# A change to a kernel

A Trainium2 kernel in Tile. Each change is traced through the code before it is run; then its result is given, and at the end why.

## The inputs

From the reference program:

~~~python
D_MODEL = 2048
BATCH = 1
SEQ = 256
DEPTH = 1
MIX_WIDTH = D_MODEL
ATTN_WIDTH = MIX_WIDTH // 2
SSM_WIDTH = MIX_WIDTH - ATTN_WIDTH
HEAD_DIM = 64
N_Q_HEADS = ATTN_WIDTH // HEAD_DIM
KV_RATIO = 8
N_KV_HEADS = N_Q_HEADS // KV_RATIO
KV_DIM = N_KV_HEADS * HEAD_DIM
WINDOW = 128
SSM_GROUP = 16
N_SSM_GROUPS = SSM_WIDTH // SSM_GROUP
STATE = 64
IN_COLS = ATTN_WIDTH + 2 * KV_DIM + SSM_WIDTH
D_FF = ((8 * D_MODEL // 3 + 255) // 256) * 256
CONV_WIDTH = 3
EPS = 1e-6
NEG = -1e30
kernel_name = "hybrid_swa_s5_convffn_sandwich_adaln"
_drawn_inputs = setup_inputs
def setup_inputs(seed: int = 0) -> dict:
    key = jax.random.key(seed)
    ks = jax.random.split(key, 32)
    nrm = jax.random.normal
    G, P, H = N_SSM_GROUPS, STATE, SSM_GROUP
    return {
        "x": nrm(ks[0], (BATCH, SEQ, D_MODEL), jnp.float32),
        "c": nrm(ks[1], (BATCH, D_MODEL), jnp.float32),
        "w_ada": nrm(ks[2], (DEPTH, D_MODEL, 6 * D_MODEL), jnp.float32) * (0.5 * D_MODEL ** -0.5),
        "b_ada": nrm(ks[3], (DEPTH, 6 * D_MODEL), jnp.float32) * 0.02,
        "g_pre_mix": 1.0 + 0.1 * nrm(ks[4], (DEPTH, D_MODEL), jnp.float32),
        "g_post_mix": 1.0 + 0.1 * nrm(ks[5], (DEPTH, D_MODEL), jnp.float32),
        "w_in": nrm(ks[6], (DEPTH, D_MODEL, IN_COLS), jnp.float32) * D_MODEL ** -0.5,
        "attn_sinks": nrm(ks[7], (DEPTH, N_Q_HEADS), jnp.float32),
        "lam_re": -0.5 + 0.01 * nrm(ks[8], (DEPTH, G, P), jnp.float32),
        "lam_im": jnp.pi * jnp.arange(P, dtype=jnp.float32)[None, None, :]
                  + 0.01 * nrm(ks[9], (DEPTH, G, P), jnp.float32),
        "log_step": jax.random.uniform(ks[10], (DEPTH, G), jnp.float32,
                                       minval=math.log(1e-3), maxval=math.log(1e-1)),
        "ssm_b_re": nrm(ks[11], (DEPTH, G, P, H), jnp.float32) * (2 * H) ** -0.5,
        "ssm_b_im": nrm(ks[12], (DEPTH, G, P, H), jnp.float32) * (2 * H) ** -0.5,
        "ssm_c_re": nrm(ks[13], (DEPTH, G, H, P), jnp.float32) * 0.5,
        "ssm_c_im": nrm(ks[14], (DEPTH, G, H, P), jnp.float32) * 0.5,
        "ssm_d": nrm(ks[15], (DEPTH, G, H), jnp.float32),
        "w_glu": nrm(ks[16], (DEPTH, SSM_WIDTH, SSM_WIDTH), jnp.float32) * SSM_WIDTH ** -0.5,
        "g_attn_out": 1.0 + 0.1 * nrm(ks[17], (DEPTH, ATTN_WIDTH), jnp.float32),
        "g_ssm_out": 1.0 + 0.1 * nrm(ks[18], (DEPTH, SSM_WIDTH), jnp.float32),
        "w_out": nrm(ks[19], (DEPTH, MIX_WIDTH, D_MODEL), jnp.float32) * MIX_WIDTH ** -0.5,
        "g_pre_ffn": 1.0 + 0.1 * nrm(ks[20], (DEPTH, D_MODEL), jnp.float32),
        "g_post_ffn": 1.0 + 0.1 * nrm(ks[21], (DEPTH, D_MODEL), jnp.float32),
        "w_up": nrm(ks[22], (DEPTH, D_MODEL, 2 * D_FF), jnp.float32) * D_MODEL ** -0.5,
        "conv_w": nrm(ks[23], (DEPTH, CONV_WIDTH, 2 * D_FF), jnp.float32) * CONV_WIDTH ** -0.5,
        "conv_b": nrm(ks[24], (DEPTH, 2 * D_FF), jnp.float32) * 0.01,
        "w_down": nrm(ks[25], (DEPTH, D_FF, D_MODEL), jnp.float32) * D_FF ** -0.5,
    }
def setup_inputs(seed=0):
    import zlib
    import numpy as np
    out = dict(_drawn_inputs(seed))
    spreads = {}
    factors = {'attn_sinks': 3.227, 'lam_re': 8.0, 'conv_b': 7.389}
    for name, (base, spread) in spreads.items():
        noise = np.random.default_rng([zlib.crc32(name.encode()), seed]).standard_normal(out[name].shape)
        drawn = base * np.exp(spread * noise) if base else spread * noise
        out[name] = __import__('jax').numpy.asarray(drawn.astype(out[name].dtype))
    for name, factor in factors.items():
        out[name] = (out[name] * factor).astype(out[name].dtype)
    return out
~~~

## The kernel

This version passes the check below.

~~~python
import math
from contextlib import ExitStack
import concourse.bass as bass
import concourse.tile as tile
from concourse import mybir
from concourse._compat import with_exitstack
F32 = mybir.dt.float32
F32R = mybir.dt.float32r
AF = mybir.ActivationFunctionType
ALU = mybir.AluOpType
AX = mybir.AxisListType
PSUM = bass.MemoryType.PSUM
DRAM = bass.MemoryType.DRAM
P = 128
D = 2048
KD = D // P
S = 256
FF = 5632
KF = FF // P
HD = 64
T = 8
NC = S // T
NQ = 32
SH = 16
EPS = 1e-6
NEG = -1e30
MAGIC = 12582912.0
TWO_PI = 2.0 * math.pi
TP1 = 6.28125
TP2 = 0.0019350051879882812
TP3 = TWO_PI - TP1 - TP2
SH_M, SC_M, GT_M, SH_F, SC_F, GT_F = range(6)
C1 = {}
_off = 0
for _n, _w in (("cT", 16), ("ident", 128), ("bT", 96), ("g_pre_mix", 16), ("g_pre_ffn", 16), ("g_post_ffn", 16),
               ("g_attn", 8), ("g_ssm", 8), ("sinks", 16), ("lam_re", 32), ("lam_im", 32), ("log_step", 32)):
    C1[_n] = (_off, _w)
    _off += _w
C1W = _off
def dap(ap, offset, dims):
    return bass.AP(tensor=ap.tensor, offset=ap.offset + offset, ap=[list(d) for d in dims])
@with_exitstack
def decoder_layer(ctx: ExitStack, tc: tile.TileContext, i, out, dbg=None, upto=99):
    nc = tc.nc
    ctx.enter_context(tc.manual_schedule(engines={mybir.EngineType.SP}))
    V, A, G, PE = nc.vector, nc.scalar, nc.gpsimd, nc.tensor
    const = ctx.enter_context(tc.tile_pool(name="const", bufs=1, reuse_waits="tile"))
    rawp = ctx.enter_context(tc.tile_pool(name="rawp", bufs=5, reuse_waits="tile"))
    keep = ctx.enter_context(tc.tile_pool(name="keep", bufs=1, reuse_waits="tile"))
    dram = ctx.enter_context(tc.tile_pool(name="dram", bufs=1, space=DRAM))
    psum = ctx.enter_context(tc.tile_pool(name="psum", bufs=1, space=PSUM))
    def bank(b, name):
        return psum.tile([P, 512], F32, tag=f"b{b}", name=name)
    cnt = [0]
    def raw(src, cols, name, q=None):
        cnt[0] += 1
        t = rawp.tile([P, 2048], F32, tag="raw", name=f"{name}_{cnt[0]}")
        (q or nc.sync).dma_start(t[:, :cols], src)
        return t
    def show(name, ap):
        if dbg is not None and name in dbg:
            nc.sync.dma_start(dbg[name], ap)
    c1 = const.tile([P, C1W], F32, name="c1")
    nc.sync.dma_start(c1, i["consts"])
    def col(name):
        o_, w_ = C1[name]
        return c1[:, o_:o_ + w_]
    ident = col("ident")
    x1 = keep.tile([P, 2, D], F32, tag="x", name="x1")
    nc.sync.dma_start(x1, i["x"])
    stat = const.tile([P, 64], F32, name="stat")
    neg_half = const.tile([P, 2], F32, name="neg_half")
    V.memset(neg_half, -0.5)
    ones = const.tile([P, P], F32, name="ones")
    V.memset(ones, 1.0)
    e_col = const.tile([P, NQ], F32, name="e_col")
    V.memset(e_col, math.e)
    csil = const.tile([P, KD], F32, name="csil")
    A.activation(csil, col("cT"), AF.Exp, scale=-1.0)
    V.tensor_scalar_add(csil, csil, 1.0)
    V.reciprocal(csil, csil)
    V.tensor_mul(csil, csil, col("cT"))
    cbc = keep.tile([P, D], F32, tag="cbc", name="cbc")
    def bcast_rows(src_cols, dst, b0):
        for n4 in range(4):
            ps = bank(b0 + n4 % 2, "ps_bc")
            for j in range(4):
                k = 4 * n4 + j
                PE.matmul(ps[:, j * P:(j + 1) * P], lhsT=src_cols[:, k:k + 1].to_broadcast([P, P]), rhs=ident,
                          start=True, stop=True)
            A.copy(dst[:, n4 * 512:(n4 + 1) * 512], ps)
    bcast_rows(csil, cbc, 6)
    ada = const.tile([P, 6 * KD], F32, name="ada")
    def ada_granule(vec, m):
        t = raw(i["w_ada"][vec, m], 2048, f"ada{vec}")
        V.tensor_tensor_reduce(t, t, cbc, 1.0, 0.0, ALU.mult, ALU.add,
                               accum_out=ada[:, vec * KD + m:vec * KD + m + 1])
    def acol(vec, m):
        return ada[:, vec * KD + m:vec * KD + m + 1]
    bp1 = const.tile([P, 6 * KD], F32, name="bp1")
    V.tensor_scalar_add(bp1, col("bT"), 1.0)
    shift = const.tile([P, 2, KD], F32, name="shift")
    scale = const.tile([P, 2, KD], F32, name="scale")
    def scale_col(which, vec, g, m):
        V.tensor_scalar(scale[:, which, m:m + 1], acol(vec, m), bp1[:, vec * KD + m:vec * KD + m + 1],
                        col(g)[:, m:m + 1], ALU.add, ALU.mult)
    def shift_col(which, vec, m):
        V.tensor_add(shift[:, which, m:m + 1], acol(vec, m), col("bT")[:, vec * KD + m:vec * KD + m + 1])
    def rstd_of(dst, sums, width, n):
        V.tensor_scalar(dst, sums, 1.0 / n, EPS, ALU.mult, ALU.add)
        G.tensor_tensor(dst, dst, neg_half[:, :width], ALU.pow)
    def act_affine(dst, src, s_, b_, *ops):
        A.activation(dst, src, AF.Identity, scale=s_, bias=b_)
    act = ctx.enter_context(tc.tile_pool(name="act", bufs=1, reuse_waits="tile"))
    s1 = ExitStack()
    p1 = s1.enter_context(tc.tile_pool(name="p1", bufs=1, reuse_waits="tile"))
    p2 = s1.enter_context(tc.tile_pool(name="p2", bufs=1, reuse_waits="tile"))
    hT = [act.tile([P, 8, S], F32, tag=f"A{j}", name=f"hT{j}") for j in range(2)]
    xn = p1.tile([P, 2, D], F32, tag="Z0", name="xn")
    for tt in range(2):
        A.activation(xn[:, tt], x1[:, tt], AF.Square, accum_out=stat[:, tt:tt + 1])
    rstd_of(stat[:, 2:4], stat[:, 0:2], 2, D)
    for tt in range(2):
        A.activation(xn[:, tt], x1[:, tt], AF.Copy, scale=stat[:, 2 + tt:3 + tt])
    for k in range(0, KD, 2):
        ps = bank(6 + (k // 2) % 2, "ps_xt")
        for kk in range(2):
            for tt in range(2):
                PE.transpose(ps[:, kk * S + tt * P:kk * S + (tt + 1) * P], xn[:, tt, (k + kk) * P:(k + kk + 1) * P], ident)
        A.copy(hT[k // 8][:, k % 8:k % 8 + 2].rearrange("p a b -> p (a b)"), ps)
    t1 = p1.tile([P, 4096], F32, tag="Z1", name="t1")
    t1o = [0]
    def tmp1(*dims):
        n = math.prod(dims)
        t = t1[:, t1o[0]:t1o[0] + n]
        t1o[0] += n
        if len(dims) > 1:
            names = "abcd"[:len(dims)]
            t = t.rearrange(f"p ({' '.join(names)}) -> p {' '.join(names)}", **dict(zip(names, dims)))
        return t
    b_in = tmp1(2, NQ, SH)
    G.dma_start(b_in, i["ssm_b"])
    b_re, b_im = b_in[:, 0], b_in[:, 1]
    lr, li = col("lam_re"), col("lam_im")
    dt, mag, ang, nn, rr, ab, sn, cs = (tmp1(NQ) for _ in range(8))
    G.tensor_tensor(dt, e_col, col("log_step"), ALU.pow)
    V.tensor_mul(mag, lr, dt)
    G.tensor_tensor(mag, e_col, mag, ALU.pow)
    V.tensor_mul(ang, li, dt)
    V.tensor_scalar(nn, ang, 1.0 / TWO_PI, MAGIC, ALU.mult, ALU.add)
    V.tensor_scalar_add(nn, nn, -MAGIC)
    V.scalar_tensor_tensor(rr, nn, -TP1, ang, ALU.mult, ALU.add)
    V.scalar_tensor_tensor(rr, nn, -TP2, rr, ALU.mult, ALU.add)
    V.scalar_tensor_tensor(rr, nn, -TP3, rr, ALU.mult, ALU.add)
    V.tensor_scalar(rr, rr, 3.1415925, -3.1415925, ALU.min, ALU.max)
    V.scalar_tensor_tensor(ab, rr, -1.0, rr, ALU.mult, ALU.max)
    half_pi = const.tile([P, 1], F32, name="half_pi")
    V.memset(half_pi, math.pi / 2)
    A.activation(sn, rr, AF.Sin)
    A.activation(cs, ab, AF.Sin, scale=-1.0, bias=half_pi)
    pw = [const.tile([P, NQ, T + 1], F32, name=f"pw{r}") for r in range(3)]
    V.memset(pw[0][:, :, 0:1], 1.0)
    V.memset(pw[1][:, :, 0:1], 0.0)
    V.tensor_mul(pw[0][:, :, 1], mag, cs)
    V.tensor_mul(pw[1][:, :, 1], mag, sn)
    ptmp = tmp1(NQ, 4)
    for n in (1, 2, 4):
        t = ptmp[:, :, :n]
        sr = pw[0][:, :, n:n + 1].to_broadcast([P, NQ, n])
        si = pw[1][:, :, n:n + 1].to_broadcast([P, NQ, n])
        zr, zi = (pw[r][:, :, 1:n + 1] for r in range(2))
        orr, oi = (pw[r][:, :, n + 1:2 * n + 1] for r in range(2))
        V.tensor_mul(orr, zr, sr)
        V.tensor_mul(t, zi, si)
        V.tensor_sub(orr, orr, t)
        V.tensor_mul(oi, zr, si)
        V.tensor_mul(t, zi, sr)
        V.tensor_add(oi, oi, t)
    V.tensor_scalar_mul(pw[2], pw[1], -1.0)
    rv = [tmp1(NQ, T) for r in range(2)]
    for j in range(T):
        for r in range(2):
            G.tensor_copy(rv[r][:, :, j], pw[r][:, :, T - j])
    den, t0, am1, fr, fi = (tmp1(NQ) for _ in range(5))
    a_re, a_im = pw[0][:, :, 1], pw[1][:, :, 1]
    V.tensor_mul(den, lr, lr)
    V.tensor_mul(t0, li, li)
    V.tensor_add(den, den, t0)
    V.reciprocal(den, den)
    V.tensor_scalar_add(am1, a_re, -1.0)
    V.tensor_mul(fr, am1, lr)
    V.tensor_mul(t0, a_im, li)
    V.tensor_add(fr, fr, t0)
    V.tensor_mul(fr, fr, den)
    V.tensor_mul(fi, a_im, lr)
    V.tensor_mul(t0, am1, li)
    V.tensor_sub(fi, fi, t0)
    V.tensor_mul(fi, fi, den)
    bb = p1.tile([P, 2, NQ, SH], F32, tag="bb", name="bb")
    btmp = tmp1(NQ, SH)
    frb = fr.unsqueeze(2).to_broadcast([P, NQ, SH])
    fib = fi.unsqueeze(2).to_broadcast([P, NQ, SH])
    V.tensor_mul(bb[:, 0], b_re, frb)
    V.tensor_mul(btmp, b_im, fib)
    V.tensor_sub(bb[:, 0], bb[:, 0], btmp)
    V.tensor_mul(bb[:, 1], b_im, frb)
    V.tensor_mul(btmp, b_re, fib)
    V.tensor_add(bb[:, 1], bb[:, 1], btmp)
    QN = 4
    def cmul(dst, p_re, p_im, m_re, m_im, op, tmp):
        V.tensor_mul(dst, p_re, m_re)
        V.tensor_mul(tmp, p_im, m_im)
        V.tensor_tensor(dst, dst, tmp, op)
    def bp(t):
        return t.unsqueeze(3).to_broadcast([P, QN, T, SH])
    def bm(t):
        return t.unsqueeze(2).to_broadcast([P, QN, T, SH])
    W = p1.tile([P, NQ, 2, P], F32, tag="WM", name="W")
    tmp = tmp1(QN, T, SH)
    def w_chunk(qc):
        qs = slice(qc * QN, (qc + 1) * QN)
        wt = act.tile([P, 2, QN, T, SH], F32, tag=f"B{qc % 2}", name=f"wt{qc}")
        rr_, ri_ = rv[0][:, qs], rv[1][:, qs]
        br_, bi_ = bb[:, 0, qs], bb[:, 1, qs]
        cmul(wt[:, 0], bp(rr_), bp(ri_), bm(br_), bm(bi_), ALU.subtract, tmp)
        cmul(wt[:, 1], bp(rr_), bp(ri_), bm(bi_), bm(br_), ALU.add, tmp)
        for q2 in range(QN // 2):
            ps = bank(7, "ps_wt")
            for qq in range(2):
                for r in range(2):
                    PE.transpose(ps[:, (qq * 2 + r) * P:(qq * 2 + r + 1) * P],
                                 wt[:, r, q2 * 2 + qq].rearrange("p a b -> p (a b)"), ident)
            q = qc * QN + q2 * 2
            A.copy(W[:, q:q + 2].rearrange("p a b c -> p (a b c)"), ps)
    czd = p2.tile([P, 2048], F32, tag="X", name="czd")
    c_in = czd[:, 0:1024].rearrange("p (a b c) -> p a b c", a=2, b=NQ)
    ztmp = czd[:, 1152:1664].rearrange("p (a b c) -> p a b c", a=QN, b=T)
    G.dma_start(c_in, i["ssm_c"])
    Z = []
    def z_chunk(qc):
        if qc == 0:
            Z.extend(p1.tile([P, NQ, T, SH], F32, tag=f"Z{r}", name=f"Z{r}") for r in range(2))
        qs = slice(qc * QN, (qc + 1) * QN)
        pr, pi, pn = (pw[r][:, qs, :T] for r in range(3))
        cr_, ci_ = c_in[:, 0, qs], c_in[:, 1, qs]
        cmul(Z[0][:, qs], bp(pr), bp(pi), bm(cr_), bm(ci_), ALU.subtract, ztmp)
        cmul(Z[1][:, qs], bp(pn), bp(pr), bm(cr_), bm(ci_), ALU.subtract, ztmp)
    W_AT = (2, 3, 4, 6, 7, 8, 9, 10)
    Z_AT = (11, 12, 14, 15)
    accA = [bank(b, f"accA{b}") for b in range(7)]
    for k in range(KD):
        hk = hT[k // 8][:, k % 8]
        with tc.high_priority():
            ada_granule(SC_M, k)
            ada_granule(SH_M, k)
            wt = raw(i["w_in_a"][k], 1792, "win")
            scale_col(0, SC_M, "g_pre_mix", k)
            shift_col(0, SH_M, k)
            A.activation(hk, hk, AF.Identity, scale=scale[:, 0, k:k + 1], bias=shift[:, 0, k:k + 1])
        for ct in range(14):
            PE.matmul(accA[ct // 2][:, (ct % 2) * S:(ct % 2 + 1) * S], lhsT=wt[:, ct * P:(ct + 1) * P], rhs=hk,
                      start=(k == 0 and ct % 2 == 0), stop=(k == KD - 1), skip_group_check=True)
        if k in W_AT:
            w_chunk(W_AT.index(k))
        if k in Z_AT:
            z_chunk(Z_AT.index(k))
    wb, rw = {}, {}
    def ld_winb(k4):
        wb[k4] = raw(i["w_in_b"][k4], 2048, "winb")
    def ld_row(n):
        rw[n] = raw(i["w_row"][n // KD, n % KD], 2048, "wrow")
    accB = []
    def mm_winb(k4):
        if k4 == 0:
            accB.extend(bank(b, f"accB{b}") for b in range(2))
        wt = wb.pop(k4)
        for kk in range(4):
            k = 4 * k4 + kk
            for ct in range(4):
                PE.matmul(accB[ct // 2][:, (ct % 2) * S:(ct % 2 + 1) * S], lhsT=wt[:, kk * 512 + ct * P:kk * 512 + (ct + 1) * P],
                          rhs=hT[k // 8][:, k % 8], start=(k == 0 and ct % 2 == 0), stop=(k == KD - 1), skip_group_check=True)
    cpad = const.tile([P, KD, 32], F32, name="cpad")
    G.memset(cpad, 0.0)
    G.tensor_copy(cpad[:, :, 0], csil)
    g1r = const.tile([P, 512], F32, name="g1r")
    rowps = []
    def mm_row(n):
        with tc.high_priority():
            mm_row_(n)
    def mm_row_(n):
        k = n % KD
        if k == 0:
            rowps.append(bank(4, "rowps"))
        t = rw.pop(n)
        ps = rowps[-1]
        for j in range(4):
            PE.matmul(ps[32 * j:32 * j + 32, :], lhsT=cpad[:, k], rhs=t[:, j * 512:(j + 1) * 512], start=(k == 0),
                      stop=(k == KD - 1), tile_position=(0, 32 * j), skip_group_check=True)
        if n == 2 * KD - 1:
            s2r = rawp.tile([P, 2048], F32, tag="raw", name="s2r")
            A.copy(s2r[:, :512], ps)
            pc = bank(4, "ps_s2")
            for j in range(4):
                PE.matmul(pc[:, j * 4:j * 4 + 4], lhsT=s2r[:, j * P:(j + 1) * P], rhs=ident[:, 0:P:32], start=True, stop=True)
            V.tensor_copy(ada[:, SC_F * KD:(SC_F + 1) * KD].rearrange("p (a b) -> p b a", a=4),
                          pc[:, :KD].rearrange("p (b a) -> p b a", b=4))
        elif k == KD - 1:
            A.copy(g1r, ps)
    ld_winb(0)
    ld_winb(1)
    uT = act.tile([P, 8, T, NC], F32, tag="B0", name="uT")
    ud = dram.tile([8, T, SH, 8, NC], F32, name="ud")
    U = act.tile([P, 64, NC], F32, tag="B1", name="U")
    for b in range(4):
        (A.copy if b % 2 == 0 else V.tensor_copy)(
            uT[:, 2 * b:2 * b + 2], accA[b].rearrange("p (m c j) -> p m j c", m=2, j=T))
        for m in (2 * b, 2 * b + 1):
            nc.sync.dma_start(ud[m].rearrange("j h g c -> (h g) j c"), uT[:, m])
    for b in range(4):
        nc.sync.dma_start(U[:, 16 * b:16 * b + 16].rearrange("p (m g) c -> p m (g c)", m=2),
                          ud[2 * b:2 * b + 2].rearrange("m j h g c -> (j h) m (g c)"))
    ld_winb(2)
    ld_winb(3)
    for n in range(10):
        ld_row(n)
    kT = p2.tile([P, S], F32, name="kT")
    vT = p2.tile([P, S], F32, name="vT")
    A.copy(kT, accA[4][:, :S])
    A.copy(vT, accA[4][:, S:])
    vtok = p2.tile([P, 2, P], F32, name="vtok")
    ps = bank(7, "ps_vt")
    for tt in range(2):
        PE.transpose(ps[:, tt * P:(tt + 1) * P], vT[:, tt * P:(tt + 1) * P], ident)
    A.copy(vtok.rearrange("p a b -> p (a b)"), ps[:, :2 * P])
    for qc in range(len(Z_AT), 8):
        z_chunk(qc)
    Vs = p2.tile([P, NQ, 2, NC], F32, tag="V", name="Vs")
    for vb in range(4):
        ps = bank((7, 2, 3, 7)[vb], "ps_v")
        for q8 in range(8):
            q = vb * 8 + q8
            for r in range(2):
                o_ = (q8 * 2 + r) * NC
                for g2 in range(2):
                    PE.matmul(ps[g2 * HD:(g2 + 1) * HD, o_:o_ + NC], lhsT=W[:, q, r, g2 * HD:(g2 + 1) * HD],
                              rhs=U[:, 2 * q + g2], start=True, stop=True, tile_position=(0, HD * g2),
                              skip_group_check=True)
        A.copy(Vs[:, vb * 8:vb * 8 + 8].rearrange("p q r c -> p (q r c)"), ps)
    X = p2.tile([P, NQ, 2, NC], F32, tag="X", name="X")
    V.memset(X[:, :, :, 0:1], 0.0)
    V.tensor_copy(X[:, :, :, 1], Vs[:, :, :, 0])
    a8 = p2.tile([P, 2, NQ, 2], F32, name="a8")
    for r in range(2):
        G.tensor_copy(a8[:, 0, :, r], pw[0][:, :, T])
        G.tensor_copy(a8[:, 1, :, r], pw[2 - r][:, :, T])
    st1 = p2.tile([P, NQ, 2], F32, name="st1")
    st2 = p2.tile([P, NQ, 2], F32, name="st2")
    def scan(c0, c1):
        for c in range(c0, c1):
            V.tensor_mul(st1, X[:, :, :, c], a8[:, 0])
            V.tensor_mul(st2, X[:, :, ::-1, c], a8[:, 1])
            V.tensor_add(st1, st1, Vs[:, :, :, c])
            V.tensor_add(X[:, :, :, c + 1], st1, st2)
    bd = act.tile([P, 2, NQ, 2 * SH], F32, tag="B0", name="bd")
    dd = p2.tile([P, T, SH], F32, name="dd")
    G.dma_start(dd, i["d_diag"])
    G.memset(bd, 0.0)
    for g2 in range(2):
        A.copy(bd[g2 * HD:(g2 + 1) * HD, :, :, g2 * SH:(g2 + 1) * SH], bb[g2 * HD:(g2 + 1) * HD])
    kd = p1.tile([P, T, P], F32, tag="bb", name="kd")
    def k_half(half):
        ps = bank((2, 3)[half], "ps_k")
        for q8 in range(4):
            for r in range(2):
                for q4 in range(4):
                    q = (half * 4 + q8) * 4 + q4
                    PE.matmul(ps[q4 * 32:(q4 + 1) * 32, q8 * P:(q8 + 1) * P], lhsT=bd[:, r, q],
                              rhs=Z[r][:, q].rearrange("p a b -> p (a b)"), start=(r == 0), stop=(r == 1),
                              tile_position=(0, 32 * q4), skip_group_check=True)
        hs = slice(half * 4, half * 4 + 4)
        A.copy(kd[:, hs].rearrange("p a b -> p (a b)"), ps)
        V.tensor_add(kd[:, hs, :SH], kd[:, hs, :SH], dd[:, hs])
    M = p1.tile([P, 64, P], F32, tag="WM", name="M")
    for n in range(4):
        G.memset(M[:, n * 16:n * 16 + 16], 0.0)
    scan(1, NC - 1)
    for n in range(10):
        mm_row(n)
    mm_winb(0)
    mm_winb(1)
    k_half(0)
    k_half(1)
    kdd = dram.tile([T, P, P], F32, name="kdd")
    nc.sync.dma_start(kdd.rearrange("a p b -> p a b"), kd)
    mm_winb(2)
    mm_winb(3)
    for n in range(10, 12):
        ld_row(n)
        mm_row(n)
    for ii in range(T):
        nc.sync.dma_start(M[ii * SH:(ii + 1) * SH, :, ii * SH:],
                          dap(kdd, 0, [[P, SH], [SH * P, 64], [1, P - ii * SH]]))
    qT = act.tile([P, 8, S], F32, tag="A0", name="qT")
    for b, src in enumerate((accA[5], accA[6], accB[0], accB[1])):
        (V.tensor_copy if b % 2 else A.copy)(qT[:, 2 * b:2 * b + 2].rearrange("p a b -> p (a b)"), src)
    X2 = [p2.tile([P, NQ // 2, 2, 2, NC], F32, tag="V", name="X2a"), act.tile([P, NQ // 2, 2, 2, NC], F32, tag="B0", name="X2b")]
    for half in range(2):
        G.memset(X2[half], 0.0)
        for g2 in range(2):
            rows = slice(g2 * HD, (g2 + 1) * HD)
            A.copy(X2[half][rows, :, :, g2], X[rows, half * 16:half * 16 + 16])
    zy = p2.tile([P, 2, T, 8, SH], F32, tag="X", name="zy")
    for yb in range(4):
        ps = bank((7, 3)[yb % 2], "ps_y")
        for n4 in range(4):
            n = yb * 4 + n4
            cs_ = slice(n4 * P, (n4 + 1) * P)
            for g4 in range(4):
                PE.matmul(ps[32 * g4:32 * g4 + 32, cs_], lhsT=U[:, 4 * n + g4], rhs=M[:, 4 * n + g4], start=True, stop=False,
                          tile_position=(0, 32 * g4), skip_group_check=True)
            for r in range(2):
                for q2 in range(2):
                    q = 2 * n + q2
                    PE.matmul(ps[HD * q2:HD * q2 + HD, cs_], lhsT=X2[q // 16][:, q % 16, r].rearrange("p a b -> p (a b)"),
                              rhs=Z[r][:, q].rearrange("p a b -> p (a b)"), start=False, stop=(r == 1),
                              tile_position=(0, HD * q2), skip_group_check=True)
        n8 = (yb % 2) * 4
        A.activation(zy[:, yb // 2, :, n8:n8 + 4].rearrange("p j n h -> p n j h"),
                     ps.rearrange("p (n j h) -> p n j h", n=4, j=T), AF.Gelu_apprx_tanh)
    zT = act.tile([P, 2, 4, NC, T], F32, tag="B1", name="zT")
    def z_part(n):
        ps = bank((7, 3)[n % 2], "ps_z")
        for jj in range(4):
            PE.transpose(ps[:, jj * P:(jj + 1) * P], zy[:, n // 2, (n % 2) * 4 + jj].rearrange("p a b -> p (a b)"), ident)
        for jj in range(4):
            (A.copy if jj % 2 else V.tensor_copy)(
                zT[:, n // 2, :, :, (n % 2) * 4 + jj], ps[:, jj * P:(jj + 1) * P].rearrange("p (a b) -> p a b", a=4))
    mask = p2.tile([P, 3 * P], F32, name="mask")
    G.dma_start(mask, i["mask"])
    ast = p2.tile([P, 16, 6], F32, name="ast")
    prob = {}
    pso = {}
    def att_scores(n):
        hp, h2 = n // 2, n % 2
        hd = hp + 8 * h2
        rows = slice(h2 * HD, (h2 + 1) * HD)
        pss = bank(h2, "ps_s")
        PE.matmul(pss[:, :P], lhsT=qT[rows, hp, :P], rhs=kT[rows, :P], start=True, stop=True)
        PE.matmul(pss[:, P:3 * P], lhsT=qT[rows, hp, P:], rhs=kT[rows, :], start=True, stop=True)
        s_ = p2.tile([P, 3 * P], F32, tag="s", name="s_", bufs=4)
        V.scalar_tensor_tensor(s_, pss[:, :3 * P], HD ** -0.5, mask, ALU.mult, ALU.add)
        st = ast[:, hd]
        sink = col("sinks")[:, hd:hd + 1]
        V.reduce_max(st[:, 0:1], s_[:, :P], axis=AX.X)
        V.reduce_max(st[:, 1:2], s_[:, P:], axis=AX.X)
        V.tensor_scalar(st[:, 0:2], st[:, 0:2], sink, -1.0, ALU.max, ALU.mult)
        A.activation(s_[:, :P], s_[:, :P], AF.Exp, bias=st[:, 0:1], accum_out=st[:, 2:3])
        A.activation(s_[:, P:], s_[:, P:], AF.Exp, bias=st[:, 1:2], accum_out=st[:, 3:4])
        A.activation(st[:, 4:6], st[:, 0:2], AF.Exp, bias=sink)
        V.tensor_add(st[:, 2:4], st[:, 2:4], st[:, 4:6])
        V.reciprocal(st[:, 2:4], st[:, 2:4])
        V.tensor_scalar_mul(s_[:, :P], s_[:, :P], st[:, 2:3])
        V.tensor_scalar_mul(s_[:, P:], s_[:, P:], st[:, 3:4])
        prob[n] = s_
    def att_values(n):
        hp, h2 = n // 2, n % 2
        rows = slice(h2 * HD, (h2 + 1) * HD)
        s_ = prob.pop(n)
        psp = bank((2, 5)[h2], "ps_p")
        for b in range(3):
            PE.transpose(psp[:, b * P:(b + 1) * P], s_[:, b * P:(b + 1) * P], ident)
        pT = p2.tile([P, 3 * P], F32, tag="pT", name="pT", bufs=2)
        A.copy(pT, psp[:, :3 * P])
        if h2 == 0:
            pso[hp] = bank(6, "ps_o")
        cp = dict(tile_position=(0, h2 * HD), skip_group_check=True)
        o = pso[hp]
        PE.matmul(o[rows, :P], lhsT=vtok[:, 0, rows], rhs=pT[:, :P], start=True, stop=True, **cp)
        PE.matmul(o[rows, P:S], lhsT=vtok[:, 0, rows], rhs=pT[:, P:2 * P], start=True, stop=False, **cp)
        PE.matmul(o[rows, P:S], lhsT=vtok[:, 1, rows], rhs=pT[:, 2 * P:], start=False, stop=True, **cp)
        if h2 == 1:
            A.copy(qT[:, hp], pso.pop(hp)[:, :S])
    wg_ = []
    LAG = 2
    for n in range(16 + LAG):
        if n < 16:
            att_scores(n)
        if n >= LAG:
            att_values(n - LAG)
        if n in (8, 9, 10, 11):
            z_part(n - 8)
        for m in (2 * n, 2 * n + 1):
            if m + 12 < 32:
                ld_row(m + 12)
                mm_row(m + 12)
            if m + 12 in (25, 27, 29, 31):
                wg_.append(raw(i["w_glu"][len(wg_)], 2048, "wglu"))
    att = qT
    def split(hi, lo, src):
        A.copy(hi, src)
        V.tensor_sub(lo, src, hi.bitcast(F32))
    def rms_rows(pools, ps, name):
        ms, r0, t = (p_.tile([P, S], F32, tag=tag, bufs=bufs, name=f"rms_{name}") for p_, tag, bufs in pools)
        V.tensor_scalar(ms, ps, 1.0 / 1024, EPS, ALU.mult, ALU.add)
        A.activation(r0, ms, AF.Sqrt)
        V.reciprocal(r0, r0)
        V.tensor_mul(t, r0, r0)
        V.tensor_mul(t, t, ms)
        V.tensor_scalar(t, t, -0.5, 1.5, ALU.mult, ALU.add)
        V.tensor_mul(r0, r0, t)
        return r0
    s1.close()
    s2 = ExitStack()
    hilo = [s2.enter_context(tc.tile_pool(name="hilo", bufs=4, reuse_waits="tile"))]
    def hl(src, name, cols=1024):
        h = hilo[0].tile([P, 1024], F32R, tag="hi", name=f"h_{name}")
        l = hilo[0].tile([P, 1024], F32R, tag="lo", name=f"l_{name}")
        split(h[:, :cols], l[:, :cols], src)
        return h, l
    p3 = s2.enter_context(tc.tile_pool(name="p3", bufs=1, reuse_waits="tile"))
    zh = p3.tile([P, 8, S], F32R, name="zh")
    zl = p3.tile([P, 8, S], F32R, name="zl")
    zf = zT.rearrange("p n m c j -> p (n m) (c j)")
    for m in range(0, 8, 2):
        split(zh[:, m:m + 2], zl[:, m:m + 2], zf[:, m:m + 2])
    psq = bank(5, "psq_a")
    for m in range(8):
        sq = p3.tile([P, S], F32, tag="sq", name="sqa", bufs=2)
        A.activation(sq, att[:, m], AF.Square)
        PE.matmul(psq[:, :S], lhsT=ones, rhs=sq, start=(m == 0), stop=(m == 7))
    r_att = rms_rows(((p3, "rms0", 1), (p3, "rms1", 1), (p3, "rms2", 1)), psq[:, :S], "att")
    mh = [None, None]
    ml = [None, None]
    mh[0] = act.tile([P, 8, S], F32R, tag="A1", name="mh0")
    ml[0] = act.tile([P, 8, S], F32R, tag="B0", name="ml0")
    for m in range(8):
        V.scalar_tensor_tensor(att[:, m], att[:, m], col("g_attn")[:, m:m + 1], r_att, ALU.mult, ALU.mult)
        if m % 4 == 3:
            sl = slice(m - 3, m + 1)
            split(mh[0][:, sl], ml[0][:, sl], att[:, sl])
    ssm = p3.tile([P, 8, S], F32, name="ssm")
    psq = bank(7, "psq_s")
    for c2 in range(4):
        wg = wg_[c2]
        for cc in range(2):
            ct = 2 * c2 + cc
            wh, wl = hl(wg[:, cc * 1024:(cc + 1) * 1024], "glu")
            ps = bank(ct % 4, "ps_g")
            n = 0
            for k in range(8):
                for l_, r_ in ((wh, zh), (wh, zl), (wl, zh)):
                    PE.matmul(ps[:, :S], lhsT=l_[:, k * P:(k + 1) * P], rhs=r_[:, k], start=(n == 0), stop=(n == 23))
                    n += 1
            sg = p3.tile([P, S], F32, tag="sg", name="sg", bufs=2)
            A.activation(sg, ps[:, :S], AF.Sigmoid)
            V.tensor_mul(ssm[:, ct], sg, zf[:, ct])
            sq = p3.tile([P, S], F32, tag="sq", name="sqs", bufs=2)
            A.activation(sq, ssm[:, ct], AF.Square)
            PE.matmul(psq[:, :S], lhsT=ones, rhs=sq, start=(ct == 0), stop=(ct == 7), skip_group_check=True)
    bg = raw(i["bg_row"], 1024, "bg")
    V.scalar_tensor_tensor(g1r, g1r, 1.0, bg[:, :512], ALU.add, ALU.add)
    V.tensor_mul(g1r, g1r, bg[:, 512:1024])
    G1 = p3.tile([P, D], F32, name="G1")
    for j in range(4):
        ps = bank(4 + j % 2, "ps_g1")
        PE.matmul(ps, lhsT=ident[:, 32 * j:32 * j + 1].to_broadcast([P, P]), rhs=g1r, start=True, stop=True)
        A.copy(G1[:, j * 512:(j + 1) * 512], ps)
    r_ssm = rms_rows(((p3, "rms0", 1), (p3, "rms3", 1), (p3, "rms2", 1)), psq[:, :S], "ssm")
    mh[1] = act.tile([P, 8, S], F32R, tag="A0", name="mh1")
    ml[1] = act.tile([P, 8, S], F32R, tag="B1", name="ml1")
    for m in range(8):
        V.scalar_tensor_tensor(ssm[:, m], ssm[:, m], col("g_ssm")[:, m:m + 1], r_ssm, ALU.mult, ALU.mult)
        if m % 2:
            split(mh[1][:, m - 1:m + 1], ml[1][:, m - 1:m + 1], ssm[:, m - 1:m + 1])
    show("mh0", mh[0].bitcast(F32))
    show("mh1", mh[1].bitcast(F32))
    def proj_tokens(acc, kk, nk, hi, lo, wh, wl, half, tts=(0, 1)):
        for tt in tts:
            tk = slice(tt * P, (tt + 1) * P)
            for a_, b_, first, last in ((hi, wh, True, False), (hi, wl, False, False), (lo, wh, False, True)):
                for n2 in range(2):
                    PE.matmul(acc[tt * 4 + half * 2 + n2], lhsT=a_[:, tk], rhs=b_[:, n2 * 512:(n2 + 1) * 512],
                              start=(kk == 0 and first), stop=(kk == nk - 1 and last))
    TAIL = 2
    acc = [bank(b, f"mix{b}") for b in range(8)]
    held = []
    for k in range(KD):
        wo = raw(i["w_out"][k], 2048, "wout")
        for half in range(2):
            wh, wl = hl(wo[:, half * 1024:(half + 1) * 1024], "wout")
            args = (acc, k, KD, mh[k // 8][:, k % 8], ml[k // 8][:, k % 8], wh, wl, half)
            if k < KD - TAIL:
                proj_tokens(*args)
            else:
                held.append(args)
        ada_granule(SH_F, k)
        shift_col(1, SH_F, k)
    for k in range(KD):
        scale_col(1, SC_F, "g_pre_ffn", k)
    for tt in range(2):
        for args in held:
            proj_tokens(*args, tts=(tt,))
    def finish_rows(pool, tt, acc, Gr, dst, o):
        cnt[0] += 1
        prod = rawp.tile([P, D], F32, tag="raw", name=f"prod_{cnt[0]}")
        for n in range(4):
            sl = slice(n * 512, (n + 1) * 512)
            junk = pool.tile([P, 512], F32, tag="junk", name="junk", bufs=1)
            A.activation(junk, acc[tt * 4 + n], AF.Square, accum_out=stat[:, o + n:o + n + 1])
            V.tensor_mul(prod[:, sl], acc[tt * 4 + n], Gr[:, sl])
        V.reduce_sum(stat[:, o + 4:o + 5], stat[:, o:o + 4], axis=AX.X)
        rstd_of(stat[:, o + 5:o + 6], stat[:, o + 4:o + 5], 1, D)
        for n in range(4):
            sl = slice(n * 512, (n + 1) * 512)
            V.scalar_tensor_tensor(dst[:, tt, sl], prod[:, sl], stat[:, o + 5:o + 6], x1[:, tt, sl], ALU.mult, ALU.add)
    hx = [(0, "A1"), (1, "A0")], [(0, "B0"), (1, "B1")]
    h2h = [act.tile([P, 8, S], F32R, tag=t, name=f"h2h{t}") for t in ("A1", "A0")]
    h2l = [act.tile([P, 8, S], F32R, tag=t, name=f"h2l{t}") for t in ("B0", "B1")]
    for tt in range(2):
        finish_rows(p3, tt, acc, G1, x1, 8 + 16 * tt)
        o = 16 + 16 * tt
        for n in range(4):
            junk = p3.tile([P, 512], F32, tag="junk", name="junk", bufs=1)
            A.activation(junk, x1[:, tt, n * 512:(n + 1) * 512], AF.Square, accum_out=stat[:, o + n:o + n + 1])
        V.reduce_sum(stat[:, o + 4:o + 5], stat[:, o:o + 4], axis=AX.X)
        rstd_of(stat[:, o + 5:o + 6], stat[:, o + 4:o + 5], 1, D)
        diag = p3.tile([P, P], F32, tag="diag", name="diag", bufs=2)
        V.tensor_scalar_mul(diag, ident, stat[:, o + 5:o + 6])
        for k4 in range(4):
            ps = bank(tt * 4 + k4, "ps_x2")
            for kk in range(4):
                k = k4 * 4 + kk
                PE.matmul(ps[:, kk * P:(kk + 1) * P], lhsT=x1[:, tt, k * P:(k + 1) * P], rhs=diag, start=True, stop=True)
            hf = p3.tile([P, 4, P], F32, tag="hf", name="hf", bufs=2)
            for kk in range(4):
                k = k4 * 4 + kk
                (V.tensor_scalar if kk % 2 else act_affine)(hf[:, kk], ps[:, kk * P:(kk + 1) * P], scale[:, 1, k:k + 1],
                                                            shift[:, 1, k:k + 1], ALU.mult, ALU.add)
            ks = slice((k4 * 4) % 8, (k4 * 4) % 8 + 4)
            tk = slice(tt * P, (tt + 1) * P)
            split(h2h[k4 // 2][:, ks, tk], h2l[k4 // 2][:, ks, tk], hf)
    show("x1", x1)
    show("h2", h2h[0].bitcast(F32))
    s2.close()
    if upto <= 3:
        return
    hilo[0] = ctx.enter_context(tc.tile_pool(name="hilo2", bufs=4, reuse_waits="tile"))
    p4 = ctx.enter_context(tc.tile_pool(name="p4", bufs=1, reuse_waits="tile"))
    ffa = p4.tile([P, KF, S], F32, name="ffa")
    cw = p4.tile([P, 2, KF, 4], F32, name="cw")
    G.dma_start(cw, i["conv"])
    def up_tile(f, vg):
        wu = raw(i["w_up"][f, vg], 2048, "wup")
        ps = bank((2 * f + vg) % 6, "ps_u")
        n = 0
        for half in range(2):
            wh, wl = hl(wu[:, half * 1024:(half + 1) * 1024], "wup")
            for k in range(8):
                for l_, r_ in ((wh, h2h), (wh, h2l), (wl, h2h)):
                    PE.matmul(ps[:, :S], lhsT=l_[:, k * P:(k + 1) * P], rhs=r_[half][:, k], start=(n == 0), stop=(n == 47))
                    n += 1
        w_ = cw[:, vg, f]
        y = p4.tile([P, S], F32, tag=f"y{vg}", name=f"y{vg}", bufs=2)
        A.activation(y, ps[:, :S], AF.Identity, scale=w_[:, 2:3], bias=w_[:, 3:4])
        V.scalar_tensor_tensor(y[:, 1:], ps[:, :S - 1], w_[:, 1:2], y[:, 1:], ALU.mult, ALU.add)
        V.scalar_tensor_tensor(y[:, 2:], ps[:, :S - 2], w_[:, 0:1], y[:, 2:], ALU.mult, ALU.add)
        return y
    for f in range(KF):
        yv = up_tile(f, 0)
        yg = up_tile(f, 1)
        A.activation(yg, yg, AF.Gelu_apprx_tanh)
        V.tensor_mul(ffa[:, f], yg, yv)
        if 4 <= f < 4 + KD:
            ada_granule(GT_F, f - 4)
    show("ffa", ffa)
    if upto <= 4:
        return
    g2c = p4.tile([P, KD], F32, name="g2c")
    V.tensor_add(g2c, ada[:, GT_F * KD:], bp1[:, GT_F * KD:])
    V.tensor_mul(g2c, g2c, col("g_post_ffn"))
    G2 = p4.tile([P, D], F32, name="G2")
    bcast_rows(g2c, G2, 6)
    acc = [bank(b, f"dn{b}") for b in range(8)]
    held = []
    for f in range(KF):
        wd = raw(i["w_down"][f], 2048, "wdn")
        fh = p4.tile([P, S], F32R, tag="fh", name="fh", bufs=3)
        fl = p4.tile([P, S], F32R, tag="fl", name="fl", bufs=3)
        split(fh, fl, ffa[:, f])
        for half in range(2):
            wh, wl = hl(wd[:, half * 1024:(half + 1) * 1024], "wdn")
            args = (acc, f, KF, fh, fl, wh, wl, half)
            if f < KF - TAIL:
                proj_tokens(*args)
            else:
                held.append(args)
    for tt in range(2):
        for args in held:
            proj_tokens(*args, tts=(tt,))
        finish_rows(p4, tt, acc, G2, x1, 48 + 8 * tt)
        nc.sync.dma_start(out[tt * P:(tt + 1) * P], x1[:, tt])
def _layout(x, c, w_ada, b_ada, g_pre_mix, g_post_mix, w_in, attn_sinks, lam_re, lam_im, log_step, ssm_b_re, ssm_b_im,
            ssm_c_re, ssm_c_im, ssm_d, w_glu, g_attn_out, g_ssm_out, w_out, g_pre_ffn, g_post_ffn, w_up, conv_w, conv_b,
            w_down):
    import numpy as np
    a = {}
    f32 = np.float32
    def cols(v):
        return v.reshape(-1, P).T
    def state(v):
        return v.reshape(NQ, 2, HD).transpose(1, 2, 0).reshape(P, NQ)
    pair = np.concatenate([np.concatenate([np.arange(HD) + h * HD for h in (m, m + 8)]) for m in range(8)])
    feat = np.arange(1024).reshape(8, 8, SH).transpose(0, 2, 1).reshape(-1)
    zfeat = (np.arange(2)[:, None, None, None] * 32 + np.arange(4)[None, :, None, None]
             + np.arange(8)[None, None, :, None] * 4) * SH + np.arange(SH)
    zfeat = zfeat.reshape(-1)
    parts = {
        "cT": cols(c[0]), "ident": np.eye(P, dtype=f32), "bT": cols(b_ada[0]), "g_pre_mix": cols(g_pre_mix[0]),
        "g_pre_ffn": cols(g_pre_ffn[0]), "g_post_ffn": cols(g_post_ffn[0]), "g_attn": cols(g_attn_out[0][pair]),
        "g_ssm": cols(g_ssm_out[0][zfeat]), "sinks": np.broadcast_to(attn_sinks[0][None], (P, 16)),
        "lam_re": state(lam_re[0]), "lam_im": state(lam_im[0]),
        "log_step": state(np.broadcast_to(log_step[0][:, None], (64, HD))),
    }
    a["consts"] = np.concatenate([parts[n] for n in C1], axis=1)
    a["x"] = x[0].reshape(2, P, D).transpose(1, 0, 2)
    a["w_ada"] = w_ada[0].T.reshape(6, KD, P, D)
    w = w_in[0]
    wq, wk, wv, wu = w[:, :1024][:, pair], w[:, 1024:1152], w[:, 1152:1280], w[:, 1280:]
    wu = wu[:, feat]
    a["w_in_a"] = np.concatenate([wu, wk, wv, wq[:, :512]], axis=1).reshape(KD, P, 1792)
    def state4(v):
        return v.reshape(NQ, 2, HD, SH).transpose(1, 2, 0, 3).reshape(P, 1, NQ, SH)
    a["ssm_b"] = np.concatenate([state4(v) for v in (ssm_b_re[0], ssm_b_im[0])], axis=1)
    a["ssm_c"] = np.concatenate([state4(v.transpose(0, 2, 1)) for v in (ssm_c_re[0], ssm_c_im[0])], axis=1)
    d = np.zeros((64, SH, SH), f32)
    d[:, np.arange(SH), np.arange(SH)] = ssm_d[0]
    a["d_diag"] = d.reshape(T, P, SH).transpose(1, 0, 2)
    a["w_in_b"] = wq[:, 512:].reshape(4, 4, P, 512).transpose(0, 2, 1, 3).reshape(4, P, 2048)
    qi, kj = np.arange(P)[:, None], np.arange(P)[None, :]
    own, prev = np.where(kj <= qi, 0.0, NEG), np.where(kj > qi, 0.0, NEG)
    a["mask"] = np.concatenate([own, prev, own], axis=1).astype(f32)
    a["w_row"] = w_ada[0].reshape(KD, P, 6, D).transpose(2, 0, 1, 3)[[GT_M, SC_F]]
    bg = np.zeros((P, 2, 512), f32)
    bg[::32, 0] = b_ada[0][2 * D:3 * D].reshape(4, 512)
    bg[::32, 1] = g_post_mix[0].reshape(4, 512)
    a["bg_row"] = bg.reshape(P, 1024)
    wg = w_glu[0][zfeat][:, zfeat]
    a["w_glu"] = wg.reshape(8, P, 4, 2, P).transpose(2, 1, 3, 0, 4).reshape(4, P, 2048)
    rows = np.concatenate([pair, 1024 + zfeat])
    a["w_out"] = w_out[0][rows].reshape(KD, P, D)
    a["w_up"] = w_up[0].reshape(KD, P, 2, KF, P).transpose(3, 2, 1, 0, 4).reshape(KF, 2, P, 2048)
    cv = np.concatenate([conv_w[0], conv_b], axis=0)
    a["conv"] = cv.reshape(4, 2, KF, P).transpose(3, 1, 2, 0)
    a["w_down"] = w_down[0].reshape(KF, P, D)
    return {k: np.ascontiguousarray(v) for k, v in a.items()}
def kernel(**inputs):
    import concourse.bacc as bacc
    import numpy as np
    from concourse.bass_utils import run_bass_kernel_spmd
    nc = bacc.Bacc("TRN2", target_bir_lowering=False, num_devices=1)
    arrays, args = {}, {}
    for name, a in _layout(**{k: np.asarray(v) for k, v in inputs.items()}).items():
        arrays[f"in_{name}_dram"] = a
        args[name] = nc.dram_tensor(f"in_{name}_dram", a.shape, mybir.dt.from_np(a.dtype), kind="ExternalInput").ap()
    out = nc.dram_tensor("out_0_dram", (S, D), F32, kind="ExternalOutput").ap()
    with tile.TileContext(nc, schedule_with_timeline_sim=True) as tc:
        decoder_layer(tc, args, out)
    r = run_bass_kernel_spmd(nc, [arrays], core_ids=[0])
    return r.results[0]["out_0_dram"].reshape(1, S, D)
~~~

## The check

Each version is built for the chip and then run in the instruction-level simulator with its race detector on. The run must end, and the outputs must be finite and agree with the reference within bounds. A version can fail by a data race, a semaphore race, a deadlock, NaN or inf, wrong values, a read of memory that it has not written, or a refusal by the build. The simulator fills memory that was never written with NaN and refuses most reads of bytes that still belong to an earlier tile. Tile gives a tile its slot at its first write; tiles of one tag take their slots in the order in which the code first writes them, while other ready work may be reordered; a deadlock over slots is found when the kernel is built.

## Change 1, to the kernel above

~~~diff
--- before.py
+++ after.py
@@ -71,8 +71,10 @@
     stat = const.tile([P, 64], F32, name="stat")
     neg_half = const.tile([P, 2], F32, name="neg_half")
     V.memset(neg_half, -0.5)
-    ones = const.tile([P, P], F32, name="ones")
+    ones = const.tile([P, 32], F32, name="ones")
     V.memset(ones, 1.0)
+    ones32 = const.tile([P, P], F32, name="ones32")
+    V.memset(ones32, 1.0 / 32)
     e_col = const.tile([P, NQ], F32, name="e_col")
     V.memset(e_col, math.e)
     csil = const.tile([P, KD], F32, name="csil")
@@ -499,6 +501,14 @@
     def split(hi, lo, src):
         A.copy(hi, src)
         V.tensor_sub(lo, src, hi.bitcast(F32))
+    def sum_part(ps, sq, m):
+        j = m % 4
+        PE.matmul(ps[32 * j:32 * j + 32, S:], lhsT=ones[:, :32], rhs=sq, start=(m < 4), stop=(m >= 4),
+                  tile_position=(0, 32 * j), skip_group_check=True)
+    def sum_all(ps):
+        t = p3.tile([P, S], F32, tag="rms0", name="sums")
+        A.copy(t, ps[:, S:])
+        PE.matmul(ps[:, :S], lhsT=ones32, rhs=t, start=True, stop=True, skip_group_check=True)
     def rms_rows(pools, ps, name):
         ms, r0, t = (p_.tile([P, S], F32, tag=tag, bufs=bufs, name=f"rms_{name}") for p_, tag, bufs in pools)
         V.tensor_scalar(ms, ps, 1.0 / 1024, EPS, ALU.mult, ALU.add)
@@ -511,23 +521,24 @@
         return r0
     s1.close()
     s2 = ExitStack()
-    hilo = [s2.enter_context(tc.tile_pool(name="hilo", bufs=4, reuse_waits="tile"))]
+    hilo = [s2.enter_context(tc.tile_pool(name="hilo", bufs=8, reuse_waits="tile"))]
     def hl(src, name, cols=1024):
         h = hilo[0].tile([P, 1024], F32R, tag="hi", name=f"h_{name}")
         l = hilo[0].tile([P, 1024], F32R, tag="lo", name=f"l_{name}")
         split(h[:, :cols], l[:, :cols], src)
         return h, l
     p3 = s2.enter_context(tc.tile_pool(name="p3", bufs=1, reuse_waits="tile"))
-    zh = p3.tile([P, 8, S], F32R, name="zh")
-    zl = p3.tile([P, 8, S], F32R, name="zl")
+    zh = p3.tile([P, 8, S], F32R, tag="zh", name="zh")
+    zl = p3.tile([P, 8, S], F32R, tag="zl", name="zl")
     zf = zT.rearrange("p n m c j -> p (n m) (c j)")
     for m in range(0, 8, 2):
         split(zh[:, m:m + 2], zl[:, m:m + 2], zf[:, m:m + 2])
     psq = bank(5, "psq_a")
     for m in range(8):
-        sq = p3.tile([P, S], F32, tag="sq", name="sqa", bufs=2)
+        sq = p3.tile([P, S], F32, tag="sq", name="sqa", bufs=4)
         A.activation(sq, att[:, m], AF.Square)
-        PE.matmul(psq[:, :S], lhsT=ones, rhs=sq, start=(m == 0), stop=(m == 7))
+        sum_part(psq, sq, m)
+    sum_all(psq)
     r_att = rms_rows(((p3, "rms0", 1), (p3, "rms1", 1), (p3, "rms2", 1)), psq[:, :S], "att")
     mh = [None, None]
     ml = [None, None]
@@ -538,7 +549,7 @@
         if m % 4 == 3:
             sl = slice(m - 3, m + 1)
             split(mh[0][:, sl], ml[0][:, sl], att[:, sl])
-    ssm = p3.tile([P, 8, S], F32, name="ssm")
+    ssm = zf
     psq = bank(7, "psq_s")
     for c2 in range(4):
         wg = wg_[c2]
@@ -554,9 +565,10 @@
             sg = p3.tile([P, S], F32, tag="sg", name="sg", bufs=2)
             A.activation(sg, ps[:, :S], AF.Sigmoid)
             V.tensor_mul(ssm[:, ct], sg, zf[:, ct])
-            sq = p3.tile([P, S], F32, tag="sq", name="sqs", bufs=2)
+            sq = p3.tile([P, S], F32, tag="sq", name="sqs", bufs=4)
             A.activation(sq, ssm[:, ct], AF.Square)
-            PE.matmul(psq[:, :S], lhsT=ones, rhs=sq, start=(ct == 0), stop=(ct == 7), skip_group_check=True)
+            sum_part(psq, sq, ct)
+    sum_all(psq)
     bg = raw(i["bg_row"], 1024, "bg")
     V.scalar_tensor_tensor(g1r, g1r, 1.0, bg[:, :512], ALU.add, ALU.add)
     V.tensor_mul(g1r, g1r, bg[:, 512:1024])
@@ -565,7 +577,7 @@
         ps = bank(4 + j % 2, "ps_g1")
         PE.matmul(ps, lhsT=ident[:, 32 * j:32 * j + 1].to_broadcast([P, P]), rhs=g1r, start=True, stop=True)
         A.copy(G1[:, j * 512:(j + 1) * 512], ps)
-    r_ssm = rms_rows(((p3, "rms0", 1), (p3, "rms3", 1), (p3, "rms2", 1)), psq[:, :S], "ssm")
+    r_ssm = rms_rows(((p3, "rms0", 1), (p3, "rms1", 1), (p3, "rms2", 1)), psq[:, :S], "ssm")
     mh[1] = act.tile([P, 8, S], F32R, tag="A0", name="mh1")
     ml[1] = act.tile([P, 8, S], F32R, tag="B1", name="ml1")
     for m in range(8):
@@ -574,6 +586,15 @@
             split(mh[1][:, m - 1:m + 1], ml[1][:, m - 1:m + 1], ssm[:, m - 1:m + 1])
     show("mh0", mh[0].bitcast(F32))
     show("mh1", mh[1].bitcast(F32))
+    def proj_held(acc, held, tt):
+        tk = slice(tt * P, (tt + 1) * P)
+        for n in range(4):
+            half, n2 = n // 2, n % 2
+            mine = [h_ for h_ in held if h_[7] == half]
+            for g, (_, kk, nk, hi, lo, wh, wl, _) in enumerate(mine):
+                for a_, b_, last in ((hi, wh, False), (hi, wl, False), (lo, wh, True)):
+                    PE.matmul(acc[tt * 4 + n], lhsT=a_[:, tk], rhs=b_[:, n2 * 512:(n2 + 1) * 512],
+                              start=False, stop=(kk == nk - 1 and last))
     def proj_tokens(acc, kk, nk, hi, lo, wh, wl, half, tts=(0, 1)):
         for tt in tts:
             tk = slice(tt * P, (tt + 1) * P)
@@ -581,7 +602,7 @@
                 for n2 in range(2):
                     PE.matmul(acc[tt * 4 + half * 2 + n2], lhsT=a_[:, tk], rhs=b_[:, n2 * 512:(n2 + 1) * 512],
                               start=(kk == 0 and first), stop=(kk == nk - 1 and last))
-    TAIL = 2
+    TAIL = 4
     acc = [bank(b, f"mix{b}") for b in range(8)]
     held = []
     for k in range(KD):
@@ -597,10 +618,7 @@
         shift_col(1, SH_F, k)
     for k in range(KD):
         scale_col(1, SC_F, "g_pre_ffn", k)
-    for tt in range(2):
-        for args in held:
-            proj_tokens(*args, tts=(tt,))
-    def finish_rows(pool, tt, acc, Gr, dst, o):
+    def finish_rows(pool, tt, acc, Gr, dst, o, store=None):
         cnt[0] += 1
         prod = rawp.tile([P, D], F32, tag="raw", name=f"prod_{cnt[0]}")
         for n in range(4):
@@ -613,9 +631,13 @@
         for n in range(4):
             sl = slice(n * 512, (n + 1) * 512)
             V.scalar_tensor_tensor(dst[:, tt, sl], prod[:, sl], stat[:, o + 5:o + 6], x1[:, tt, sl], ALU.mult, ALU.add)
+            if store is not None:
+                nc.sync.dma_start(store[tt * P:(tt + 1) * P, sl], dst[:, tt, sl])
     hx = [(0, "A1"), (1, "A0")], [(0, "B0"), (1, "B1")]
     h2h = [act.tile([P, 8, S], F32R, tag=t, name=f"h2h{t}") for t in ("A1", "A0")]
     h2l = [act.tile([P, 8, S], F32R, tag=t, name=f"h2l{t}") for t in ("B0", "B1")]
+    for tt in range(2):
+        proj_held(acc, held, tt)
     for tt in range(2):
         finish_rows(p3, tt, acc, G1, x1, 8 + 16 * tt)
         o = 16 + 16 * tt
@@ -624,6 +646,7 @@
             A.activation(junk, x1[:, tt, n * 512:(n + 1) * 512], AF.Square, accum_out=stat[:, o + n:o + n + 1])
         V.reduce_sum(stat[:, o + 4:o + 5], stat[:, o:o + 4], axis=AX.X)
         rstd_of(stat[:, o + 5:o + 6], stat[:, o + 4:o + 5], 1, D)
+        hfs = p3.tile([P, KD, P], F32, tag=("zh", "zl")[tt], name="hfs")
         diag = p3.tile([P, P], F32, tag="diag", name="diag", bufs=2)
         V.tensor_scalar_mul(diag, ident, stat[:, o + 5:o + 6])
         for k4 in range(4):
@@ -631,7 +654,7 @@
             for kk in range(4):
                 k = k4 * 4 + kk
                 PE.matmul(ps[:, kk * P:(kk + 1) * P], lhsT=x1[:, tt, k * P:(k + 1) * P], rhs=diag, start=True, stop=True)
-            hf = p3.tile([P, 4, P], F32, tag="hf", name="hf", bufs=2)
+            hf = hfs[:, k4 * 4:k4 * 4 + 4]
             for kk in range(4):
                 k = k4 * 4 + kk
                 (V.tensor_scalar if kk % 2 else act_affine)(hf[:, kk], ps[:, kk * P:(kk + 1) * P], scale[:, 1, k:k + 1],
@@ -644,7 +667,7 @@
     s2.close()
     if upto <= 3:
         return
-    hilo[0] = ctx.enter_context(tc.tile_pool(name="hilo2", bufs=4, reuse_waits="tile"))
+    hilo[0] = ctx.enter_context(tc.tile_pool(name="hilo2", bufs=5, reuse_waits="tile"))
     p4 = ctx.enter_context(tc.tile_pool(name="p4", bufs=1, reuse_waits="tile"))
     ffa = p4.tile([P, KF, S], F32, name="ffa")
     cw = p4.tile([P, 2, KF, 4], F32, name="cw")
@@ -678,7 +701,7 @@
     g2c = p4.tile([P, KD], F32, name="g2c")
     V.tensor_add(g2c, ada[:, GT_F * KD:], bp1[:, GT_F * KD:])
     V.tensor_mul(g2c, g2c, col("g_post_ffn"))
-    G2 = p4.tile([P, D], F32, name="G2")
+    G2 = keep.tile([P, D], F32, tag="cbc", name="G2")
     bcast_rows(g2c, G2, 6)
     acc = [bank(b, f"dn{b}") for b in range(8)]
     held = []
@@ -690,15 +713,14 @@
         for half in range(2):
             wh, wl = hl(wd[:, half * 1024:(half + 1) * 1024], "wdn")
             args = (acc, f, KF, fh, fl, wh, wl, half)
-            if f < KF - TAIL:
+            if f < KF - 2:
                 proj_tokens(*args)
             else:
                 held.append(args)
     for tt in range(2):
-        for args in held:
-            proj_tokens(*args, tts=(tt,))
-        finish_rows(p4, tt, acc, G2, x1, 48 + 8 * tt)
-        nc.sync.dma_start(out[tt * P:(tt + 1) * P], x1[:, tt])
+        proj_held(acc, held, tt)
+    for tt in range(2):
+        finish_rows(p4, tt, acc, G2, x1, 48 + 8 * tt, out)
 def _layout(x, c, w_ada, b_ada, g_pre_mix, g_post_mix, w_in, attn_sinks, lam_re, lam_im, log_step, ssm_b_re, ssm_b_im,
             ssm_c_re, ssm_c_im, ssm_d, w_glu, g_attn_out, g_ssm_out, w_out, g_pre_ffn, g_post_ffn, w_up, conv_w, conv_b,
             w_down):
~~~

### Trace

1. The diff in order.
 - `ones` shrinks to `[P, 32]`; new const tile `ones32` `[P, P]` filled with 1/32.
 - `sum_part` writes four 32-partition strips in columns 256..511 of a PSUM bank; `sum_all` copies them to a `p3` tile of tag `rms0`, then matmuls into columns 0..255.
 - `hilo` goes from 4 to 8 buffers; `zh`/`zl` get named tags; `sq` gets 4 buffers.
 - `psq` on banks 5 and 7 goes through `sum_part`/`sum_all`.
 - `ssm` stops being a `p3` tile and becomes `zf`, a view of `zT` (pool `act`, tag `B1`). `r_ssm` moves from `rms3` to `rms1`.
 - `proj_held` is new; `TAIL` is 4 for w_out; the held loop moves below the `h2h`/`h2l` tile() calls.
 - `finish_rows` can store per 512 columns; `hfs` reuses tags `zh`/`zl` in place of `hf`.
 - `hilo2` gets 5 buffers, `G2` moves to `keep` tag `cbc`, and the w_down tail is 2.

2. `ones` and the sums. The only readers of `ones` are in `sum_part`, as `ones[:, :32]`; both constants are memset at the top.
 For m=0, j=0: output partitions 0..31, start=True. m=3: partitions 96..127, start=True. m=4: partitions 0..31 again, start=False, so it adds. m=7: strip 3, stop=True.
 Does one strip's start clear another's bits? The Trainium skill's PSUM page says a first matmul clears the bank only on the quadrants it writes, and each strip is exactly one quadrant, so no.
 `sum_all` adds 128 partitions, with each strip's sum repeated 32 times, times 1/32. That is the total over all eight m.
 Its start=True matmul hits the same bank that `A.copy(t, ps[:, S:])` reads, but it takes `t` as rhs, so it follows the copy. The values are right.

3. Tag `rms0`, one buffer: `t` is written, read by the matmul, then `ms` is written by `V.tensor_scalar(ms, ps, ...)`, which reads that matmul's output. No cycle.
 `rms1`: `r_att`'s last reader is the m=7 multiply on `att`, which needs nothing of `r_ssm`. Closed.

4. Space, in bytes per partition. const: 1664 (c1) + 256 + 8 + 128 + 512 + 128 + 64 + 384 + 384 + 128 + 128 + 4 + 3456 (pw) + 2048 + 2048 = 11340. rawp 40960, keep 24576, act 4 × 8192 = 32768. The base is 109644.
 - s1: p1 is 16384 + 16384 + 4096 + 32768 = 69632; p2 is 8192 + 8192 + 3072 + 512 + 512 + 512 + 1536 + 384 + 6144 + 3072 = 32128. Total 211404.
 - s2: hilo 8 × 2 × 4096 = 65536; p3 is 8192 + 8192 (zh, zl) + 4096 (sq) + 3072 (rms0..2) + 2048 (sg) + 8192 (G1) + 2048 + 1024 = 36864. Total 212044.
 - Last phase: hilo2 40960; p4 is 45056 + 1408 + 4096 + 64 + 6144 + 2048 = 58816. Total 209420.
 The skill gives about 208 KiB usable, about 212800. The tightest phase leaves about 800 bytes, and 32-byte padding of `neg_half` and `half_pi` takes 52. It fits on these figures.

5. `ssm = zf`. First the compute loop: `V.tensor_mul(ssm[:, ct], sg, zf[:, ct])` is an in-place product with matching addresses. Are old `zf` values needed later? `zh` and `zl` were split for all m earlier in the code, and the write at ct comes after those reads by dependency. The values are fine.

6. Now the lifetime of that storage. `zT = act.tile([P, 2, 4, NC, T], F32, tag="B1", name="zT")`, and `act` has `bufs=1`. The next tile of that tag is `ml[1] = act.tile([P, 8, S], F32R, tag="B1", name="ml1")`, an unchanged line.
 Before the change, `zT`'s last read was the multiply at ct=7, so `B1` was free when `ml1` was first written. Does that still hold with `ssm` living in `zT`?
 The loop after `r_ssm`:
 - m=0: `V.scalar_tensor_tensor(ssm[:, 0], ssm[:, 0], ...)` reads and writes `zT`.
 - m=1: the same on row 1, then `split(mh[1][:, 0:2], ml[1][:, 0:2], ssm[:, 0:2])`. `A.copy(hi, src)` writes `mh1` in `A0`, vacated by `att`; that one can go. `V.tensor_sub(lo, src, hi.bitcast(F32))` writes `ml1` for the first time and reads `zT`.
 - m=3, 5, 7: further reads of `zT`, each by a subtract writing `ml1`.
 The m=1 subtract needs the single `B1` slot. That slot becomes free on the release of `zT`, which depends on every accessor of `zT`, including this same subtract and the ones at m=3, 5 and 7. The instruction waits for a release that waits for it.

7. Could anything break that cycle? A second slot would, but `act` is `bufs=1` and neither tile() call passes `bufs`. A different tag would, but both lines read `B1`. Using `ssm` as a separate tile would, but the diff deletes `ssm = p3.tile(...)`. A rearranged view of `zT` is still an access to `zT`. Reordering cannot help, since one instruction both reads the old tile and opens the new one. `reuse_waits="tile"` does not alter who must finish first in this cycle. The cycle stands on every schedule.

8. Remaining places, briefly. With `TAIL = 4`, k=12..15 hold 8 `hi` and 8 `lo` tiles, equal to 8 slots, and no later `hl` is called in that pool. The w_down tail holds 4 of 5, and 2 of 3 `fh`.
 `proj_held`: `h_[7]` is `half`; n=0 takes half 0, n2 0; n=3 takes half 1, n2 1. start=False continues the group opened at kk=0; stop falls at kk=15 (or 43) on `(lo, wh, True)`. All products are present.

9. `h2h`/`h2l` are named before `proj_held`, but a slot is taken at the first write, in the splits after `finish_rows`. `hfs` is 16 × 128 floats, 8192 bytes, matching `zh`/`zl`, whose last readers are the glu matmuls. `G2` in `cbc` is first written after the last `ada_granule(GT_F, 15)` at f=19. The stores read each 512-column piece after its write.

10. Weighing: sums, space, held matmuls and the other tag reuses come out clean. The certain fault is step 6: `ml1` cannot get slot `B1` while its own source `zT` still occupies it. The forecast is a deadlock over slots, found when the kernel is built.

Verdict before the run: it deadlocks (chance of passing: 3 in 100).

### Result

The version deadlocked.

~~~text
DeadlockException: Deadlock detected!
Tile ml1_2524 (needed by I-2528, InstTensorTensor from kernel.py::503) is waiting for a slot of tag 'B1' of pool 'act' (bufs=1); all of that tag's slots are held by zT_1564.
Tile h_wout_3007 (needed by I-3009, InstTensorCopy from kernel.py::502) is waiting for a slot of tag 'hi' of pool 'hilo' (bufs=8); all of that tag's slots are held by h_wout_2855, h_wout_2871, h_wout_2893, h_wout_2909, h_wout_2931, h_wout_2947, h_wout_2969, h_wout_2985.
If the tiles on a line above must be live at the same time, raise bufs= for their tag or give some of them another tag.
  line 788, in kernel: with tile.TileContext(nc, schedule_with_timeline_sim=True) as tc:
~~~

## Trying a fix

Step 6 found this. `ml1_2524` is the tile that it names. Instruction I-2528 is its subtract, at line 503, and `zT_1564` holds the one `B1` slot of `act`. The `h_wout_3007` line likely follows from it, through splits queued behind the stalled subtract. `ml1` needs storage separate from its source; tag `zl` is idle then.

~~~diff
--- before.py
+++ after.py
@@ -580,5 +580,5 @@
     r_ssm = rms_rows(((p3, "rms0", 1), (p3, "rms1", 1), (p3, "rms2", 1)), psq[:, :S], "ssm")
     mh[1] = act.tile([P, 8, S], F32R, tag="A0", name="mh1")
-    ml[1] = act.tile([P, 8, S], F32R, tag="B1", name="ml1")
+    ml[1] = p3.tile([P, 8, S], F32R, tag="zl", name="ml1")
     for m in range(8):
         V.scalar_tensor_tensor(ssm[:, m], ssm[:, m], col("g_ssm")[:, m:m + 1], r_ssm, ALU.mult, ALU.mult)
~~~

`ml1` now waits only for the glu matmuls that read `zl`, all ahead of `r_ssm`. Its last readers, the held matmuls, precede the tt=1 `hfs` in `zl`. `zT` is released after the m=7 subtract, before `h2l` takes `B1`. All these tiles are 8192 bytes, so step 4's totals stay. The risks are that the eight `hi` slots hide a fault of their own, or that the tight space total is off. Neither appears in the printed order. Chance of passing: 88 in 100.

The patched version passed the check.

The pass confirms that moving `ml1` to `zl` cures the fault; the patched version was not run on a chip. The wait of `ml1` for `zl` follows from the data already, through `r_ssm`; the tt=1 `hfs` also waits for every matmul that reads `ml1`, and all of those stand earlier in the code. "through splits queued behind the stalled subtract" is false: at 38 numbers per k from `ml1_2524`, `h_wout_2855` to `h_wout_2985` are k=8..11, so the copies that open those `hi` tiles were ordered. Their matmuls, which read `ml1`, keep the `hi` slots held.

## Why change 1 failed

The deciding rule is given with the check: a tile takes its slot at its first write, and with one slot that write must follow the last use of the tile before it. In the kernel above, `ssm` was a `p3` tile, so `zT` was finished after the multiply at ct=7.

The second line of the message is a consequence of the first. The eight held `hi` tiles are those of k=8..11, two halves each. Their matmuls read `ml[1]`, which never got its slot and so was never written, and k=12 found no `hi` slot. The matmuls of k=0..7 read `ml[0]` and could release theirs. The patched version passes with `TAIL = 4` and `bufs=8` unchanged.

On a chip. The build stops while the instructions are being ordered, so no program exists and nothing reaches a chip.

The trace in hindsight. Step 6 decided the case. The sums of step 4 hold when recounted.

Step 7's remark on `reuse_waits="tile"` rested on an option whose meaning is not printed; the result bears it out for this case. The trace did not foresee the second waiting line, on `hi`, but step 8's count of 8 tiles in 8 slots stands, since the patched version keeps both. That pass also settles, in the simulator, the doubts over the strip sums, `proj_held` and the tight space, which the repair leaves as they were.

To carry over. When a separate tile is replaced by a view of an older one, list every later tile of the older one's tag, and check that with `bufs=1` no use of the view is in the instruction that first writes such a tile, or has to wait for that write.
